# A change to a kernel

A Trainium2 kernel in raw Bass. Each change is traced through the code before it is run; then its result is given, and at the end why.

## The inputs

From the reference program:

~~~python
D_MODEL = 1024
BATCH = 1
SEQ = 512
DEPTH = 4
N_MIXERS = 3
SB_HEAD_DIM = 128
SB_HEADS = D_MODEL // SB_HEAD_DIM
DIFF_HALF_DIM = 128
DIFF_HEADS = D_MODEL // (2 * DIFF_HALF_DIM)
MEM_HEAD_DIM = 64
MEM_HEADS = 4
MEM_LEN = 256
MEM_WIDTH = MEM_HEADS * MEM_HEAD_DIM
MIX_WIDTH = D_MODEL
IN_WIDTH = 3 * MIX_WIDTH + MEM_WIDTH
OUT_IN_WIDTH = MIX_WIDTH + MEM_WIDTH
CONV_WIDTH = 3
D_FF = -(-8 * D_MODEL // (3 * 256)) * 256
BLOCK_Q = 128
N_DIFF = (DEPTH + 1) // 3
N_CONV = DEPTH // 3
NORM_EPS = 1e-6
HEAD_NORM_EPS = 1e-5
LAMBDA_STD = 0.1
DEPTH_2 = 1
D_A = D_MODEL
SGU_CHUNK = 128
SGU_GROUPS = 8
RWKV_HEAD = 64
D_B = D_MODEL
N_HEADS_B = D_B // RWKV_HEAD
LORA_W = _lora_dim(1.8, 0.5)
LORA_A = _lora_dim(1.8, 0.5)
LORA_G = _lora_dim(0.6, 0.8)
C_B = 3 * D_B + LORA_W + LORA_A + LORA_G
P_TOTAL = 2 * D_A + C_B + 2 * D_MODEL
D_FF_2 = 4 * D_MODEL
LN_EPS = 1e-5
GN_EPS = 64e-5
_first_inputs = second_inputs
_narrow_inputs = second_inputs
def setup_inputs(seed=0):
    out = dict(first_inputs(seed))
    for name, value in second_inputs(seed + 1).items():
        if name != "x":
            out[name + "_2"] = value
    return out
def setup_inputs(seed=0):
    import zlib
    import numpy as np
    out = dict(_drawn_inputs(seed))
    spreads = {}
    factors = {}
    for name, (base, spread) in spreads.items():
        noise = np.random.default_rng([zlib.crc32(name.encode()), seed]).standard_normal(out[name].shape)
        drawn = base * np.exp(spread * noise) if base else spread * noise
        out[name] = __import__('jax').numpy.asarray(drawn.astype(out[name].dtype))
    for name, factor in factors.items():
        out[name] = (out[name] * factor).astype(out[name].dtype)
    return out
~~~

## The kernel

This version passes the check below. Parts that the changes do not touch are left out, as marked.

~~~python
import math
from contextlib import ExitStack
import numpy as np
import concourse.bass as bass
from concourse import mybir
F32 = mybir.dt.float32
F32R = mybir.dt.float32r
ALU = mybir.AluOpType
ACT = mybir.ActivationFunctionType
AX = mybir.AxisListType
S_ = 512
D = 1024
KT = D // 128
# ... lines 14 to 27 left out
K_END = 2565
# ... lines 29 to 52 left out
class Tally:
    def __init__(self, handle):
        self.handle, self.n, self.value, self.counted = handle, 0, {}, False
    def up(self, *keys, by=1):
        self.n += by
        for k in keys:
            self.value[k] = self.n
        return self.handle, by
    def at(self, key):
        return self.handle, self.value[key] if self.counted else 0
    def now(self):
        return self.handle, self.n
class Nothing:
    def then_inc(self, sem, by):
        return self
class Engine:
    def __init__(self, e):
        self.e, self.passed, self.table = e, {}, None
    def wait_ge(self, sem, value):
        if self.e is not None and self.passed.get(id(sem), 0) < value:
            self.passed[id(sem)] = value
            self.e.wait_ge(sem, value)
    def mm(self, out, l, r, start, stop, skip=False):
        return self.e.matmul(out, l, r, start=start, stop=stop, skip_group_check=skip) if self.e else Nothing()
    def tp(self, out, in_, ident):
        return self.e.transpose(out, in_, ident) if self.e else Nothing()
    def act(self, out, in_, func, scale=1.0, bias=0.0, accum=None):
        if not self.e:
            return Nothing()
        table = TABLES.get(func)
        if table and table != self.table:
            self.table = table
            if table == EXPSET:
                self.e.preload_act_table_set(EXPSET)
        if func == ACT.Copy:
            return self.e.activation(out, in_, func, scale=scale)
        return self.e.activation(out, in_, func, bias=bias, scale=scale, accum_out=accum)
    def tt(self, out, a, b, op):
        return self.e.tensor_tensor(out, a, b, op) if self.e else Nothing()
# ... lines 92 to 95 left out
    def stt(self, out, a, s, b, op0, op1):
        return self.e.scalar_tensor_tensor(out=out, in0=a, scalar=s, in1=b, op0=op0, op1=op1) if self.e else Nothing()
    def cp(self, out, in_):
        return self.e.tensor_copy(out, in_) if self.e else Nothing()
# ... lines 100 to 116 left out
    def dma(self, out, in_):
        return self.e.dma_start(out, in_) if self.e else Nothing()
# ... lines 119 to 124 left out
        for k0, kc, src, a0 in parts:
            j = -(-kc // -(-kc // (USZ // width)))
            self.parts += [(k0 + x, min(j, kc - x), src, a0 + x) for x in range(0, kc, j)]
        self.width, self.form, self.ntok, self.norm, self.bank, self.needs, self.gives, self.arg = (
            width, form, ntok, norm, bank, tuple(needs), tuple(gives), arg)
        self.lat, self.later, self.dve = lat, tuple(later), dve
class Step:
    def __init__(self, name, *args, pe=0.0, lat=0.0, far=3.0, act=0.0, dve=0.0, pool=0.0, wait=0.15, gap=0.1, hold=False, needs=(),
                 gives=(), group=None, last=False):
        self.name, self.args, self.pe, self.lat, self.far, self.needs, self.gives = name, args, pe, lat, far, tuple(needs), tuple(gives)
        self.parts, self.wait, self.gap, self.hold = (act, dve, pool), wait, gap, hold
        self.group, self.last = group, last
def job_steps(job, grain=2):
    out = []
    for cg in range(job.c0, job.c0 + job.ncols, job.width):
# ... lines 140 to 143 left out
        for pi, (k0, kc, src, a0) in enumerate(job.parts):
            for mi in range(tiles):
                for ka in range(0, kc, grain):
# ... lines 147 to 149 left out
                    out.append(Step("mm", job, cg, pi, mi, ka, kb, pe=cols * (kb - ka), group=(job.name, cg, pi), last=last,
                                    needs=job.needs if cg == job.c0 and pi == 0 else job.later if pi else (),
                                    lat=job.lat if end else 0.0, act=tiles / 2 * 1.75 if end and job.form == "N" else 1.05 if mi == 0 and ka == 0 and grain > 1 else 0.0,
                                    dve=1.25 if mi == 0 and ka == 0 and not end else job.dve * tiles if end and job.form == "T" else 0.0,
                                    gives=job.gives if end and cg + job.width >= job.c0 + job.ncols else ()))
# ... lines 155 to 161 left out
def arrange(*chains, even=0):
    t, free, given, at, ready, holder, out = 0.0, [0.0] * 3, {}, [0] * len(chains), [0.0] * len(chains), None, []
    left = [sum(s.pe + s.lat for s in c) for c in chains]
    while any(i < len(c) for i, c in zip(at, chains)):
        best = None
        for n, c in enumerate(chains):
# ... lines 168 to 172 left out
            begin = max([t if s.pe else 0.0, ready[n]] + [given[x] for x in s.needs])
# ... lines 174 to 176 left out
        begin, _, n = best
# ... lines 178 to 199 left out
def stick_steps(l, heads, u):
    out = []
    for h in heads:
        out += [Step("stick_scores", l, h, u, pe=2.2, far=0.0, needs=[("qkv", l, h // 2)] + ([("head", l, h - 2)] if h > 1 else []),
                     gives=[("scored", l, h)])]
        for b in range(3):
            out += [Step("stick_log", l, h, u, b, far=0.0, act=(1.9, 1.9, 1.25)[b], gives=[("ln", l, h, b)])]
        for b in range(3):
            out += [Step("stick_plus", l, h, u, b, far=0.0, wait=0.0, dve=(0.7, 0.7, 0.42)[b], pool=(0.3, 0.55, 0.3)[b], needs=[("ln", l, h, b)],
                         gives=[("log", l, h, b)])]
        for b in range(3):
            out += [Step("stick_high", l, h, u, b, far=0.0, wait=0.0, act=(0.6, 0.6, 0.35)[b], needs=[("log", l, h, b)], gives=[("high", l, h, b)])]
        for b in range(3):
            out += [Step("stick_low", l, h, u, b, far=0.0, wait=0.0, dve=(0.69, 0.69, 0.42)[b], needs=[("high", l, h, b)],
                         gives=[("split", l, h, b)])]
        out += [Step("stick_sums", l, h, u, pe=2.6, far=0.0, act=1.4, pool=1.0, needs=[("split", l, h, b) for b in range(3)],
                     gives=[("exp", l, h)]),
                Step("stick_values", l, h, u, pe=2.2, far=0.0, act=0.6, dve=0.69, needs=[("exp", l, h)] + ([("mem", l)] if h >= 4 else []),
                     gives=[("head", l, h)])]
    return out
def diff_steps(l, heads, u):
    out = []
    for h in heads:
        def scores(q):
            w = 0.27 * (q + 1)
            return [Step("diff_scores", l, h, q, 0, u, pe=0.22 * (q + 1), dve=w + 0.4, needs=[("qkv", l, h)] if q == 3 else []),
                    Step("diff_scores", l, h, q, 1, u, pe=0.22 * (q + 1), far=0.0, dve=w + 0.4, gap=0.6 + 0.11 * (q + 1),
                         gives=[("exp", l, h, q)] + ([("scored", l, h)] if q == 0 else []))]
        def turn(q):
            return [Step("diff_probs", l, h, q, u, far=0.0, wait=0.0, dve=0.7 + 0.2 * (q + 1), needs=[("exp", l, h, q)], gives=[("probs", l, h, q)]),
# ... lines 230 to 234 left out
def mem_steps(l):
    out = []
    for n in range(4):
        out += [Step("mem_scores", l, n, pe=0.9, far=0.0, dve=1.6, gap=3.2, gives=[("mem_exp", l, n)], needs=[("mq", l)] if n == 0 else []),
                Step("mem_probs", l, n, far=0.0, wait=0.0, dve=1.8, needs=[("mem_exp", l, n)], gives=[("mem_probs", l, n)]),
# ... lines 240 to 268 left out
def conv_jobs(l):
# ... lines 270 to 272 left out
    for g in range(4):
        jobs.append(Job(("cc", l, g), W, l, D + 256 * g, 256, a, "conv_c", norm=2 * l, arg=g))
        jobs.append(Job(("ch", l, g), W, l, 2 * D + 256 * g, 256, a, "conv_h", norm=2 * l, arg=g))
        jobs.append(Job(("cb", l, g), W, l, 256 * g, 256, a, "conv_b", norm=2 * l, arg=g, needs=[("mem", l)] if g >= 2 else [],
                        gives=[("head", l, 2 * g), ("head", l, 2 * g + 1)]))
# ... lines 278 to 296 left out
def pair_steps(p, u):
# ... lines 298 to 307 left out
    out += [vec("rw_lora", pe=2.6, dve=1.75, wait=1.9), vec("rw_unit", dve=0.5, gap=0.8, gives=[("kk2", p)])]
# ... lines 309 to 326 left out
    for ck in range(8):
        out += [vec("rw_step_a", ck, pe=0.25, dve=0.29, hold=True), vec("rw_step_b", ck, pe=0.6, dve=0.29, wait=-0.25, hold=True,
                                                                        lat=0.0 if ck < 7 else 1.2)]
    out += [vec("rw_out", pe=0.9, dve=0.75, gap=0.8, hold=True), Step("rw_var", p, u, pe=0.9, lat=1.6),
            vec("rw_end", dve=2.3, gives=[("end", p)])]
    return out
def held_jobs():
    W, a = ("w_in_2", 0), [(0, KT, "a", 0)]
    return [Job("held_v", W, "s", D, D, a, "held_v", form="N", norm=9, arg=0),
            Job("held_u", W, "s", 0, D, a, "held", norm=9, arg=8),
            Job("held_b", W, "s", C_GATE + D, D, a, "held", norm=9, arg=16),
            Job("held_a", W, "s", C_GATE, D, a, "held", norm=9, arg=24, gives=[("held",)])]
def mix_jobs(name, Wp, src, needs, later):
    return [Job((name, "mix", mp), (Wp, 0), "s", 256 * mp, 256, [(0, KT, src, 0)], "mix_" + name, norm=9, arg=mp,
                needs=needs, later=later, bank=[6, 7] if mp % 2 == 0 else [0, 1]) for mp in range(4)]
def the_order():
    stages = []
    def stage(ring, *chains, even=0):
        stages.append((ring, arrange(*chains, even=even)))
    order_mem = [Step("load_mem")]
    for l in range(DEPTH):
        W = ("w_mem_kv", l)
# ... lines 349 to 355 stand in the diff
        norm = [Step("norm", 2 * l, pe=2.5, lat=4.0)]
        if KINDS[l] == 2:
            jobs = conv_jobs(l) + out_jobs(l)
            ring, sides = [0, 1, 2, 3], [mem_steps(l)]
        else:
            jobs = qkv_jobs(l) + out_jobs(l)
            steps, n = (stick_steps, 8) if KINDS[l] == 0 else (diff_steps, 4)
# ... lines 363 to 365 left out
        cut = next(i for i, s in enumerate(both) if s.name == "mm" and s.args[0].name == ("out", l, 1))
# ... lines 367 to 370 left out
        stage([0, 1, 2, 3], main[:8] + [Step("norm", 2 * l + 1, pe=2.5, lat=4.0)] + main[8:])
    stage([0], [Step("norm", 8), Step("first_end")])
# ... lines 373 to 375 left out
    stage([0, 1, 2, 3], lora[:8] + [Step("norm", 9)] + lora[8:])
    pairs = [[s for p in range(u, 8, 2) for s in pair_steps(p, u)] for u in range(2)]
    side = [Step("load_v", needs=[("end", 6)])]
    side += [Step("rw_store", p, far=0.0, dve=0.62, wait=0.7, hold=p == 7, needs=[("end", p)], gives=[("o", p)]) for p in range(8)]
# ... lines 380 to 400 left out
    for ring, steps in stages:
        turn, later = 0, []
        for s in steps:
# ... lines 404 to 411 left out
            if key not in unit:
# ... lines 413 to 415 left out
                order += [("split_high", unit[key] + AHEAD), ("split_low", unit[key] + AHEAD - 1)]
# ... lines 417 to 425 left out
                later = [("evict", job, cg, tile[2], bank[tile])]
# ... lines 427 to 431 left out
FLAT = [(0, 0, 512), (1, 512, 512), (2, 1024, 256)]
class Semaphores:
    def __init__(self, new):
        self.all = []
        def t(name):
# ... lines 437 to 442 stand in the diff
        self.x_spill, self.x_back, self.sgu_w_in, self.sgu_in = t("x_spill"), t("x_back"), t("sgu_w_in"), t("sgu_in")
        self.out = t("out")
        self.held_out = [t(f"held_out{i}") for i in range(2)]
        self.held_in, self.gate_in = [t(f"held_in{i}") for i in range(2)], [t(f"gate_in{i}") for i in range(4)]
        self.v_in, self.scan_in = [t(f"v_in{q}") for q in range(4)], t("scan_in")
        self.lora_in = [t(f"lora_in{u}") for u in range(2)]
        self.product, self.turned, self.meansq, self.attended = t("product"), t("turned"), t("meansq"), t("attended")
        self.rw_product = [t(f"rw_product{u}") for u in range(2)]
        self.weight_hi, self.norm_hi, self.square, self.rstd = t("weight_hi"), t("norm_hi"), t("square"), t("rstd")
        self.act_evict, self.act_attn, self.act_value, self.act_turn = t("act_evict"), t("act_attn"), t("act_value"), t("act_turn")
        self.rw_act = [t(f"rw_act{u}") for u in range(2)]
        self.weight_lo, self.norm_lo, self.evict, self.operand_lo = t("weight_lo"), t("norm_lo"), t("evict"), t("operand_lo")
        self.dve_attn, self.dve_value = t("dve_attn"), t("dve_value")
        self.rw_dve = [t(f"rw_dve{u}") for u in range(2)]
        self.zeros, self.square_sum, self.gated, self.diagonal = t("zeros"), t("square_sum"), t("gated"), t("diagonal")
# ... lines 458 to 460 left out
class Kernel:
    def __init__(self, d, m, P, sems, order, plan):
        self.d, self.m, self.P, self.S, self.order, self.plan = d, m, P, sems, order, plan
        self.c, self.v, self.st = m["c"], m["v"], m["st"]
        self.ident = m["c"][:, K_IDENT:K_IDENT + 128]
    def bank(self, b):
        return self.P[:, b, :]
    def const(self, k, n=128):
# ... lines 469 to 476 left out
    def operand(self, src):
        m = self.m
        if src in ("a", "mo", "sgu"):
            return m["aH"], m["aL"]
        if src == "mix":
            return m["mixH"], m["mixL"]
        if src == "mem":
            return m["memH"], m["memL"]
# ... lines 485 to 489 left out
def tensor_program(e, K):
    m, P, S, c = K.m, K.P, K.S, K.c
    ident, bank = K.ident, K.bank
    freed = {}
    def take(*banks):
        for b in banks:
            if b in freed:
                tally, key = freed[b]
                e.wait_ge(*tally.at(key))
    def load_mem():
# ... lines 500 to 519 stand in the diff
                e.wait_ge(*S.x_in[q].at(0))
            b = 4 + k % 2
            take(b)
            for i in range(4):
                t = e.tp(P[:, b, 128 * i:128 * i + 128], m["xn"][:, i, 128 * k:128 * k + 128], ident)
            t.then_inc(*S.turned.up(("x", k)))
            freed[b] = (S.evict, ("x", 0, k))
    def mm(job, cg, pi, mi, ka, kb, u, b):
        hi, lo = K.weights(u)
        k0, kc, src, a0 = job.parts[pi]
        H, L = K.operand(src)
        last_part = pi == len(job.parts) - 1
        if pi == 0 and ka == 0 and (job.form == "T" or mi % 2 == 0):
            take(b)
# ... lines 534 to 537 left out
        for k in range(ka, kb):
            if src == "a":
                e.wait_ge(*S.norm_lo.at((job.norm, k0 + k)))
            elif src == "mem":
                e.wait_ge(*S.norm_lo.at(("mem", k0 + k)))
            elif src == "mix" or src == "mo":
                e.wait_ge(*S.dve_value.at((job.l, k0 + k)))
            else:
                e.wait_ge(*S.operand_lo.at((src, job.l, k0 + k)))
# ... lines 547 to 574 left out
        freed[6] = freed[7] = (S.rstd, (n, "read"))
    def mem_norm():
        accm = m["memT"][:, 0, :]
        e.wait_ge(*S.const_in.at(0))
        e.wait_ge(*S.square_sum.at(("mem", KT - 1)))
        take(6, 7)
        e.mm(P[:, 7, 0:256], K.const(K_MEAN), accm, True, True)
        for q in range(2):
            t = e.mm(P[:, 6, q:q + 1], accm[:, 128 * q:128 * q + 128], K.const(K_MEAN, 1), True, True)
        t.then_inc(*S.meansq.up("mem"))
        freed[6] = freed[7] = (S.rstd, ("mem", "read"))
    def mem_lambda():
        e.wait_ge(*S.evict.at("lambda"))
        take(5)
        e.mm(P[:, 5, 0:2], K.const(K_ONES), K.st[:, 0:2], True, True).then_inc(*S.meansq.up("lambda"))
        freed[5] = (S.rstd, "lambda")
    def mem_scores(l, n):
# ... lines 592 to 595 left out
        for q in range(2):
            tok = 256 * (n % 2) + 128 * q
            for h in range(2):
                rows = slice(64 * h, 64 * h + 64)
                t = e.mm(P[:, 5 + h, 256 * q:256 * q + 256], m["mq"][rows, ht, tok:tok + 128], km[rows, 256 * ht:256 * ht + 256],
                         True, True)
        t.then_inc(*S.attended.up(("mem_scores", l, n)))
        freed[5] = freed[6] = (S.act_attn, ("mem_exp", l, n))
    def mem_turn(l, n):
        e.wait_ge(*S.dve_attn.at(("mem_probs", l, n)))
# ... lines 606 to 661 left out
        freed[B] = (S.dve_value, (l, h))
# ... lines 663 to 676 left out
        freed[b] = (S.act_attn, ("turned", l, h, q))
# ... lines 678 to 695 left out
        freed[b] = (S.act_attn, ("mean_read", l, h))
# ... lines 697 to 750 left out
    def rw_gram(p, u, n):
        A, js = m["rw"][u], ((2, 1), (0, 2))[n]
        src = (A["aa"], A["S2"])[n]
# ... lines 754 to 756 left out
        for ck in range(8):
            for h in range(2):
                rows = slice(64 * h, 64 * h + 64)
# ... lines 760 to 764 left out
    def rw_first(p, u):
        A = m["rw"][u]
        take(3 * u, 3 * u + 1)
        for ck in range(8):
            for h in range(2):
                rows, x = slice(64 * h, 64 * h + 64), ck % 2
# ... lines 771 to 855 left out
    def rw_step_a(p, u, ck):
        A, x, q = m["rw"][u], ck % 2, ck // 2
        rows, cs = slice(64 * x, 64 * x + 64), slice(64 * ck, 64 * ck + 64)
# ... lines 859 to 868 left out
    def rw_step_b(p, u, ck):
        A, x, q = m["rw"][u], ck % 2, ck // 2
        rows = slice(64 * x, 64 * x + 64)
# ... lines 872 to 886 left out
    def rw_out(p, u):
# ... lines 888 to 890 left out
        e.mm(bank(3 * u), K.const(K_BONES), m["rw"][u]["r"], True, True).then_inc(*S.rw_product[u].up((p, "mean")))
        rw_free(u, 0, S.rw_dve[u], (p, "centred"))
    def rw_var(p, u):
        e.wait_ge(*S.rw_act[u].at((p, "squared")))
        take(3 * u)
        e.mm(bank(3 * u), K.const(K_BONES), m["rw"][u]["k"], True, True).then_inc(*S.rw_product[u].up((p, "var")))
        rw_free(u, 0, S.rw_act[u], (p, "var_read"))
    def sgu_turn():
        e.wait_ge(*S.sgu_w_in.at(0))
        for b in range(2):
            take(4 + b)
            for i in range(4):
                t = e.tp(P[:, 4 + b, 128 * i:128 * i + 128], m["wsn"][:, 4 * b + i, :], ident)
            t.then_inc(*S.turned.up(("ws", b)))
            freed[4 + b] = (S.evict, ("ws", b))
    def sgu_mix(g):
# ... lines 907 to 909 left out
        take(b)
# ... lines 911 to 915 left out
        freed[b] = (S.evict, ("sgu_s", g))
    def finish():
        for k in range(KT):
            b = k % 4
            e.wait_ge(*S.evict.at(("y", k)))
            take(b)
            for q in range(4):
# ... lines 923 to 929 stand in the diff
                rw_first=rw_first, rw_level_a=rw_level_a, rw_level_b=rw_level_b, rw_level_c=rw_level_c, rw_init=rw_init,
                rw_solve=rw_solve, rw_start=rw_start, rw_step_a=rw_step_a, rw_step_b=rw_step_b, rw_out=rw_out, rw_var=rw_var, sgu_turn=sgu_turn,
                sgu_mix=sgu_mix, finish=finish, mm=mm)
    for name, *args in K.order:
        if name in todo:
            todo[name](*args)
def scalar_program(e, K):
    m, P, S, c, v, st = K.m, K.P, K.S, K.c, K.v, K.st
    bank = K.bank
    eps = lambda j: c[:, K_EPS + j:K_EPS + j + 1]
    def split_high(u):
        if u >= len(K.plan):
            return
        s, n = u % NSLOT, K.plan[u][2] * K.plan[u][4]
        e.wait_ge(*S.weights_in[s].at(u))
        if u >= NSLOT:
            e.wait_ge(*S.product.at(("unit", u - NSLOT)))
        e.act(m["hi"][s][:, 0:n], m["raw"][s][:, 0:n], ACT.Copy).then_inc(*S.weight_hi.up(u))
    def norm_tile(n, k):
# ... lines 949 to 955 left out
        if k == 0:
            e.act(m["acc"][:, :], x, ACT.Square).then_inc(*S.square.up((n, k)))
        else:
            if k > 2:
                e.wait_ge(*S.square_sum.at((n, k - 2)))
            e.act((m["sq"][:, :], m["scr"][:, 3, :])[k % 2], x, ACT.Square).then_inc(*S.square.up((n, k)))
# ... lines 962 to 997 stand in the diff
        e.act(R, o, ACT.Ln, 1.0, eps(0)).then_inc(*S.rstd.up())
        first = S.rstd.now()
        e.act(rc, oc, ACT.Ln, 1.0, eps(0)).then_inc(*S.rstd.up((key, "read")))
        second = S.rstd.now()
        e.wait_ge(*first)
# ... lines 1003 to 1007 left out
    def mem_norm():
        e.wait_ge(*S.const_in.at(0))
        e.act(m["cR"][:, :], c[:, K_NTRI:K_NTRI + 256], ACT.Copy).then_inc(*S.act_evict.up("signs"))
        rsqrt2("mem", m["memT"][:, 1, :], P[:, 7, 0:256], st[:, 6:8], P[:, 6, 0:2])
    def mem_lambda():
        e.wait_ge(*S.meansq.at("lambda"))
        e.act(st[:, 2:4], P[:, 5, 0:2], ACT.Exp).then_inc(*S.rstd.up("lambda"))
    def evict(job, cg, tile, b):
        o, key, post = bank(b), (job.name, cg, tile), job.post
        mt = (cg - (0 if job.post in ("add", "x") else job.c0)) // 128 + tile
        if post == "memv":
            kv = m["kvs"][:, job.arg % 2, :]
            e.wait_ge(*S.product.at(key))
            e.wait_ge(*S.rstd.at("mem"))
# ... lines 1022 to 1090 left out
    def mem_scores(l, h):
# ... lines 1092 to 1108 left out
    def stick_log(l, h, u, n):
# ... lines 1110 to 1115 left out
        e.wait_ge(*S.act_attn.now())
# ... lines 1117 to 1237 left out
    def rw_out(p, u):
# ... lines 1239 to 1243 left out
        e.act(A["k"], A["r"], ACT.Square).then_inc(*mine.up((p, "squared")))
    def rw_var(p, u):
# ... lines 1246 to 1248 left out
        e.wait_ge(*mine.now())
# ... lines 1250 to 1275 left out
    def sgu_inverse():
# ... lines 1277 to 1279 left out
        e.wait_ge(*S.act_turn.now())
        e.act(a[:, :, 2], a[:, :, 2], ACT.Exp, -0.5).then_inc(*S.act_turn.up("ln"))
    def finish():
        for k in range(KT):
            e.wait_ge(*S.turned.at(("y", k)))
            e.act(m["y"][:, :, 128 * k:128 * k + 128], bank(k % 4).rearrange("p (q n) -> p q n", q=4), ACT.Copy
                  ).then_inc(*S.act_evict.up(("y", k)))
    todo = dict(load_mem=load_mem, load_x=load_x, norm=norm, mem_norm=mem_norm, mem_lambda=mem_lambda, mem_scores=mem_scores, mem_turn=mem_turn,
# ... lines 1288 to 1292 left out
                sgu_inverse=sgu_inverse, sgu_mix=sgu_mix, finish=finish, split_high=split_high, evict=evict)
    for name, *args in K.order:
        if name in todo:
            todo[name](*args)
def vector_program(e, K):
    m, P, S, c, v, st = K.m, K.P, K.S, K.c, K.v, K.st
# ... lines 1299 to 1301 left out
    def split_low(u):
        if u >= len(K.plan) or u < AHEAD and u < S.weight_lo.n:
            return
        s, n = u % NSLOT, K.plan[u][2] * K.plan[u][4]
        e.wait_ge(*S.weight_hi.at(u))
        e.tt(m["lo"][s][:, 0:n], m["raw"][s][:, 0:n], m["hi"][s][:, 0:n].bitcast(F32), ALU.subtract).then_inc(*S.weight_lo.up(u))
    def norm_low(n, k):
        gc = GAIN[n]
        if gc is not None:
            e.wait_ge(*S.norm_hi.at((n, k)))
# ... lines 1312 to 1328 stand in the diff
            e.cp(m["x"][:, k, :], bank(4 + k % 2)).then_inc(*S.evict.up(("x", 0, k)))
            written[k] = ("x", 0, k)
        if k:
            norm_low(0, k - 1)
    def mem_norm():
        e.wait_ge(*S.evict.at("rows"))
        e.tt(st[:, 0:1], v[:, 104:105], v[:, 105:106], ALU.mult)
        e.tt(st[:, 1:2], v[:, 106:107], v[:, 107:108], ALU.mult).then_inc(*S.evict.up("lambda"))
    def mem_lambda():
        e.wait_ge(*S.const_in.at(0))
        e.wait_ge(*S.rstd.at("lambda"))
        e.tt(st[:, 4:5], st[:, 3:4], st[:, 2:3], ALU.subtract).then_inc(*S.evict.up())
        e.wait_ge(*S.evict.now())
        e.ts(st[:, 4:5], st[:, 4:5], -lam0, None, ALU.add)
        e.ts(v[:, 108:110], v[:, 108:110], 1.0 - lam0, None, ALU.mult).then_inc(*S.evict.up("lambda set"))
    def evict(job, cg, tile, b):
        o, key, post, R = bank(b), (job.name, cg, tile), job.post, m["R"][:, :]
        mt = (cg - (0 if job.post in ("add", "x") else job.c0)) // 128 + tile
# ... lines 1347 to 1349 left out
        if post == "memk":
            e.wait_ge(*S.rstd.at("mem"))
            if job.arg >= 2:
                e.wait_ge(*S.kv_out[job.arg - 2].at(0))
            e.tt(m["kvs"][:, job.arg % 2, MEM * mt:MEM * mt + MEM], o[:, 0:MEM], m["memT"][:, 1, :], ALU.mult).then_inc(*S.evict.up(key))
# ... lines 1355 to 1382 left out
        elif post == "conv_h":
# ... lines 1384 to 1388 left out
            e.wait_ge(*S.evict.now())
            e.ts(y, u[:, 2:514], v[:, 80 + ch:81 + ch], None, ALU.mult).then_inc(*S.dve_attn.up())
            e.wait_ge(*S.dve_attn.now())
            e.stt(y, u[:, 1:513], v[:, 72 + ch:73 + ch], y, ALU.mult, ALU.add).then_inc(*S.dve_attn.up())
            e.wait_ge(*S.dve_attn.now())
            e.stt(y, u[:, 0:512], v[:, 64 + ch:65 + ch], y, ALU.mult, ALU.add).then_inc(*S.dve_attn.up(("conv", job.l, ch)))
        elif post == "conv_b":
# ... lines 1396 to 1399 left out
            e.tt(m["mixL"][:, ch, :], y, m["mixH"][:, ch, :].bitcast(F32), ALU.subtract).then_inc(*S.dve_value.up((job.l, ch)))
# ... lines 1401 to 1403 left out
        elif post in ("ffn_up", "ffn2"):
# ... lines 1405 to 1408 left out
            else:
                e.wait_ge(*S.rstd.at(job.norm))
                e.tt(w, o, R, ALU.mult).then_inc(*S.evict.up(key))
                e.wait_ge(*S.evict.now())
                e.stt(y, w, 0.0, w, ALU.max, ALU.mult).then_inc(*S.evict.up(("y",) + key))
            e.wait_ge(*S.act_turn.at(key))
            e.tt(m["bL"][:, f % 16, :], y, m["bH"][:, f % 16, :].bitcast(F32), ALU.subtract).then_inc(*S.operand_lo.up(("b", job.l, f)))
# ... lines 1416 to 1424 left out
        elif post == "shift":
# ... lines 1426 to 1430 left out
            e.wait_ge(*S.evict.now())
            e.ts(A[name], tmp, v[:, 256 + 8 * j + p:257 + 8 * j + p], None, ALU.mult).then_inc(*S.rw_dve[u].up())
            e.wait_ge(*S.rw_dve[u].now())
# ... lines 1434 to 1444 left out
        elif post == "mix_a":
# ... lines 1446 to 1449 left out
            e.wait_ge(*S.evict.now())
# ... lines 1451 to 1459 left out
    def mem_scores(l, h):
# ... lines 1461 to 1465 left out
    def mem_probs(l, h):
# ... lines 1467 to 1599 left out
    def rw_first(p, u):
# ... lines 1601 to 1605 left out
        e.wait_ge(*mine.now())
# ... lines 1607 to 1609 left out
        e.wait_ge(*mine.now())
# ... lines 1611 to 1629 left out
    def rw_solve(p, u):
        A, mine = m["rw"][u], S.rw_dve[u]
        e.wait_ge(*S.rw_product[u].at((p, "WT")))
        for x in range(2):
            e.cp(parity(A["lwd"], x), q8(P[:, 3 * u + 1 + x, 0:256])).then_inc(*mine.up((p, "WT", x)))
        e.memset(A["St"][:, :], 0.0).then_inc(*mine.up((p, "S", 0)))
    def rw_step_a(p, u, ck):
        A, q, rows = m["rw"][u], ck // 2, slice(64 * (ck % 2), 64 * (ck % 2) + 64)
        e.wait_ge(*S.rw_product[u].at((p, "Y", ck)))
        e.tt(A["Y"][rows, :].rearrange("p (h f) -> p h f", h=2), P[rows, 3 * u + 1:3 * u + 3, 256:320],
             A["cs"].rearrange("p (h q f) -> p h q f", h=2, f=64)[rows, ::1 - 2 * (ck % 2), q, :], ALU.add).then_inc(*S.rw_dve[u].up((p, "Y", ck)))
# ... lines 1641 to 1646 left out
    def rw_out(p, u):
        A, mine = m["rw"][u], S.rw_dve[u]
        e.wait_ge(*S.rw_product[u].at((p, "O", 7)))
        e.cp(parity(A["r"], 1), q8(P[:, 3 * u + 2, 0:256])).then_inc(*mine.up((p, "O1")))
        e.wait_ge(*S.rw_product[u].at((p, "mean")))
        e.stt(A["r"], bank(3 * u), -1.0 / 64, A["r"], ALU.mult, ALU.add).then_inc(*mine.up((p, "centred")))
    def rw_end(p, u):
        A, mine = m["rw"][u], S.rw_dve[u]
        e.wait_ge(*S.rw_act[u].at((p, "inv")))
        e.stt(A["r"], A["r"], K.vec(6, p), A["k"], ALU.mult, ALU.mult).then_inc(*mine.up())
        e.wait_ge(*mine.now())
        e.stt(A["r"], A["r"], K.vec(7, p), A["v"], ALU.add, ALU.add).then_inc(*mine.up())
        e.wait_ge(*mine.now())
        e.wait_ge(*S.x_spill.at(0))
        e.tt(m["o"][:, p, :], A["r"], A["g"], ALU.mult).then_inc(*mine.up((p, "o")))
    def rw_store(p):
# ... lines 1663 to 1665 left out
        e.tt(m["bL"][:, p, :], m["o"][:, p, :], m["bH"][:, p, :].bitcast(F32), ALU.subtract).then_inc(*S.operand_lo.up(("rw", "s", p)))
    def sgu_turn():
        up = c[:, K_UP:K_UP + 128].unsqueeze(1).to_broadcast([128, 4, 128])
        for b in range(2):
            e.wait_ge(*S.turned.at(("ws", b)))
            e.tt(m["wsT"][:, 4 * b:4 * b + 4, :], bank(4 + b).rearrange("p (g i) -> p g i", g=4), up, ALU.mult
                 ).then_inc(*S.evict.up(("ws", b)))
    def sgu_stats(q):
# ... lines 1674 to 1678 left out
        e.wait_ge(*S.evict.now())
        e.aggr(ag, bs).then_inc(*S.evict.up(("aggr", q)))
    def sgu_norm(q, j):
# ... lines 1682 to 1684 left out
        e.stt(y, y, ag[:, 0:1], m["lnw"][:, n], ALU.subtract, ALU.mult).then_inc(*S.evict.up())
        e.wait_ge(*S.act_turn.at("ln"))
        e.wait_ge(*S.evict.now())
        e.stt(y, y, rs, m["lnb"][:, n], ALU.mult, ALU.add).then_inc(*S.evict.up(("ln", q, j)))
# ... lines 1689 to 1699 left out
    def sgu_low(g):
        e.wait_ge(*S.act_turn.at(("sgu", g)))
        e.tt(m["aL"][:, g, :], (m["acc"], m["sq"])[g % 2][:, :], m["aH"][:, g, :].bitcast(F32), ALU.subtract
             ).then_inc(*S.operand_lo.up(("sgu", "s", g)))
    def finish():
        e.wait_ge(*S.rstd.at(11))
        for k in range(KT):
# ... lines 1707 to 1713 stand in the diff
                rw_level_b=rw_level_b, rw_level_c=rw_level_c, rw_solve=rw_solve, rw_step_a=rw_step_a, rw_step_b=rw_step_b,
                rw_out=rw_out, rw_end=rw_end, rw_store=rw_store, sgu_turn=sgu_turn, sgu_stats=sgu_stats,
                sgu_norm=sgu_norm, sgu_mix=sgu_mix, finish=finish, split_low=split_low, evict=evict)
    for name, *args in K.order:
        if name in todo:
            todo[name](*args)
def pool_program(e, K):
    m, S = K.m, K.S
    R = m["R"][:, :]
    def square_sum(n, k, acc, sq):
        e.wait_ge(*S.square.at((n, k)))
# ... lines 1725 to 1727 left out
    def load_mem():
        e.memset(m["rows"][:, :, :], 0.0).then_inc(*S.zeros.up("rows"))
        for k in range(1, KT):
            square_sum("mem", k, m["memT"][:, 0, :], m["memT"][:, k, :])
    def load_x(k):
# ... lines 1733 to 1739 left out
        mt = (cg - (0 if job.post in ("add", "x") else job.c0)) // 128 + tile
# ... lines 1741 to 1766 left out
    todo = dict(load_mem=load_mem, load_x=load_x, first_end=first_end, evict=evict, stick_plus=stick_plus, stick_sums=stick_sums)
    for name, *args in K.order:
        if name in todo:
            todo[name](*args)
def sync_program(e, K):
    m, d, S = K.m, K.d, K.S
    def fetch(u):
        if u < len(K.plan):
# ... lines 1775 to 1778 left out
            e.dma(m["raw"][s][:, 0:n].rearrange("p (k n) -> p k n", n=w),
                  d[W[0]][W[1], k0 * 128:(k0 + kc) * 128, c0:c0 + w].rearrange("(k p) n -> p k n", p=128)
                  ).then_inc(*S.weights_in[s].up(u, by=16))
    def split_low(u):
        if u > 2:
            fetch(u + NSLOT)
    def load_mem():
        xs = d["x"][0].rearrange("(t p) d -> p t d", p=128)
        e.dma(m["c"][:, 0:128], d["const"][:, 0:128]).then_inc(*S.ident_in.up(0, by=16))
        e.dma(m["memn"][:, :, :], d["mem"][0].rearrange("(t p) d -> p t d", p=128)).then_inc(*S.mem_in.up(0, by=16))
# ... lines 1789 to 1799 stand in the diff
        e.dma(d["kv"][l], m["kvs"][:, l % 2, :]).then_inc(*S.kv_out[l].up(0, by=16))
    def reload(l):
        e.dma(m["kv"][:, :, :].rearrange("p a n -> p (a n)"), d["kv"][l]).then_inc(*S.kv_in.up(l, by=16))
    def mem_first():
        for l in range(DEPTH):
            e.wait_ge(*S.kv_out[l].at(0))
        reload(0)
    def mem_values(l, h):
        if h == 0 and l == KINDS.index(1) + 1:
            e.wait_ge(*S.attended.at(("turn", l - 1, 2, 0)))
            e.dma(m["c"][:, K_SCAN:K_SCAN + 512], d["const"][:, K_SCAN:K_SCAN + 512]).then_inc(*S.scan_in.up(0, by=16))
# ... lines 1811 to 1813 left out
    def first_end():
        for k in range(KT):
            e.wait_ge(*S.evict.at(("x", 9, k)))
        e.dma(d["spill"].rearrange("p (k n) -> p k n", n=S_), m["x"][:, :, :]).then_inc(*S.x_spill.up(0, by=16))
    def rw_begin(p, u):
# ... lines 1819 to 1823 left out
        e.dma(lw[0:64, 0, :], d["w_lora_w_2"][0, :, here]).then_inc(*S.lora_in[u].up(by=16))
        e.dma(lw[64:128, 0, :], d["a_lora_w_2"][0, :, here]).then_inc(*S.lora_in[u].up(by=16))
        e.dma(lw[:, 1, :], d["g_lora_w_2"][0, 0:128, here]).then_inc(*S.lora_in[u].up(by=16))
        e.dma(lw[0:32, 2, :], d["g_lora_w_2"][0, 128:160, here]).then_inc(*S.lora_in[u].up(p, by=16))
    def evict(job, cg, tile, b):
        if job.post == "held_v":
            i = 2 * (cg - D) // 256 + tile
            e.wait_ge(*S.act_evict.at((job.name, cg, tile)))
            e.dma(d["held_v"][:, 2 * tile:2 * tile + 2, cg - D:cg - D + 256], m["hold"][i % 2].rearrange("p (j n) -> p j n", j=2)
                  ).then_inc(*S.held_out[i % 2].up(i, by=16))
        elif job.post == "held":
            i = job.arg + (cg - job.c0) // 128 + tile
            e.wait_ge(*S.evict.at((job.name, cg, tile)))
            e.dma(d["held"][i - 8], m["hold"][i % 2]).then_inc(*S.held_out[i % 2].up(i, by=16))
# ... lines 1838 to 1841 left out
    def load_v():
# ... lines 1843 to 1845 left out
        for q in range(4):
            e.dma(m["vg"][:, q, :], d["held_v"][:, q, :]).then_inc(*S.v_in[q].up(0, by=16))
    def load_u(g):
# ... lines 1849 to 1853 left out
        e.dma(m["hold"][g % 2], d["held"][g]).then_inc(*S.held_in[g % 2].up(g, by=16))
# ... lines 1855 to 1857 left out
    def load_gate(i):
# ... lines 1859 to 1869 left out
        e.dma(m["scr"][:, i % 4, :], d["held"][8 + i]).then_inc(*S.gate_in[i % 4].up(i, by=16))
    def sgu_load():
        e.wait_ge(*S.rw_dve[1].at((7, "o")))
        e.dma(m["wsn"][:, :, :], d["sgu_w_2"][0].rearrange("g i j -> i g j")).then_inc(*S.sgu_w_in.up(0, by=16))
        e.dma(m["lnw"][:, :], d["sgu_ln_w_2"][0:1, :].to_broadcast([128, D])).then_inc(*S.sgu_in.up(by=16))
        e.dma(m["lnb"][:, :], d["sgu_ln_b_2"][0:1, :].to_broadcast([128, D])).then_inc(*S.sgu_in.up(by=16))
        e.dma(m["sb"][0:1, :], d["sgu_b_2"].rearrange("a g i -> a (g i)")).then_inc(*S.sgu_in.up(0, by=16))
# ... lines 1877 to 1882 left out
    def load_x_back():
        for k in range(KT):
            e.wait_ge(*S.operand_lo.at(("rw", "s", k)))
        e.dma(m["x"][:, :, :], d["spill"].rearrange("p (k n) -> p k n", n=S_)).then_inc(*S.x_back.up(0, by=16))
    def finish():
        o = d["out"][0].rearrange("(t p) d -> p t d", p=128)
        for k in range(1, KT, 2):
            e.wait_ge(*S.act_evict.at(("y", k)))
            e.dma(o[:, :, 128 * k - 128:128 * k + 128], m["y"][:, :, 128 * k - 128:128 * k + 128]).then_inc(*S.out.up(k, by=16))
        e.wait_ge(*S.out.now())
    todo = dict(load_mem=load_mem, mem_store=mem_store, mem_first=mem_first, mem_values=mem_values, first_end=first_end,
# ... lines 1894 to 1898 left out
def memory_map(nc):
    pos = [(int(nc.sbuf_base) + 63) // 64 * 64]
    m = {}
    def at(name, shape, dt=F32, off=None):
        n = 4 * int(np.prod(shape))
        o = pos[0] if off is None else off
        if off is None:
            pos[0] += (n + 63) // 64 * 64
        m[name] = nc.alloc_sbuf_tensor_at(name, [128] + list(shape), dt, offset=o)
        return o
# ... lines 1909 to 1917 left out
    big = at("bH", [16, S_], F32R)
    bL = at("bL", [16, S_], F32R)
    cc = at("c", [K_END])
    at("v", [384])
    at("st", [48])
# ... lines 1923 to 1926 left out
    at("sq", [S_])
    at("scr", [4, S_])
    ex = pos[0]
    exn = int(nc.sbuf_usable_end) // 64 * 64 - ex
    at("xn", [4, D], off=big)
    at("memn", [2, D], off=big + 16384)
    at("memT", [KT, MEM], off=big + 24576)
    at("rows", [3, 128], off=big + 32768)
    at("memH", [KT, MEM], F32R, off=big + 40960)
    at("memL", [KT, MEM], F32R, off=big + 49152)
    at("kvs", [2, 1024], off=big + 57344)
    at("mixH", [8, S_], F32R, off=big)
    at("mixL", [8, S_], F32R, off=big + 16384)
    at("mp", [4, 256], off=big + 16384 + 8192)
    at("mpT", [2, S_], off=big + 16384 + 12288)
    at("q", [4, S_], off=big + 32768)
    at("k", [4, S_], off=big + 40960)
    at("vn", [2, 4, 256], off=big + 49152)
    at("mq", [2, S_], off=big + 57344)
# ... lines 1946 to 1951 left out
    at("ds1", [2, S_], off=big + 61440)
# ... lines 1953 to 1965 left out
        at(n, sh, off=r[0])
# ... lines 1967 to 1995 left out
def second_order_program(nc, d):
    m = memory_map(nc)
    order, plan = the_order()
    with ExitStack() as ctx:
        psum = ctx.enter_context(nc.psum_tensor("P", [128, 8, 512], F32))
        S = Semaphores(lambda name: ctx.enter_context(nc.semaphore(name)))
        K = Kernel(d, m, psum, S, order, plan)
# ... lines 2003 to 2025 left out
def kernel(**inputs):
# ... lines 2027 to 2036 left out
    d["const"] = nc.dram_tensor("const_dram", c.shape, F32, kind="ExternalInput").ap()
# ... lines 2038 to 2045 left out
~~~

## The check

Each version is built for the chip and then run in the instruction-level simulator with its race detector on. The run must end, and the outputs must be finite and agree with the reference within bounds. A version can fail by a data race, a semaphore race, a deadlock, NaN or inf, wrong values, a read of memory that it has not written, or a refusal by the build. The simulator fills memory that was never written with NaN and refuses most reads of bytes that still belong to an earlier tile.

## Change 1, to the kernel above

~~~diff
--- before.py
+++ after.py
@@ -349,7 +349,7 @@
         order_mem += job_steps(Job(("memk", l), W, l, 0, 256, [(0, KT, "mem", 0)], "memk", norm="mem", arg=l))
         order_mem += job_steps(Job(("memv", l), W, l, 256, 256, [(0, KT, "mem", 0)], "memv", form="N", ntok=2, norm="mem", arg=l))
         order_mem += [Step("mem_store", l)]
-    load = [Step("begin", lat=12.0)] + [Step("load_x", k, pe=0.45, lat=1.5) for k in range(KT + 1)]
+    load = [Step("begin", lat=13.0), Step("turn_rows", pe=0.35, lat=1.0)] + [Step("load_x", k, pe=0.45, lat=1.5) for k in range(KT + 1)]
     stage([0, 1, 2, 3], load, order_mem[:9] + [Step("mem_norm")] + order_mem[9:13] + [Step("mem_lambda")] + order_mem[13:])
     stage([0], [Step("mem_first")])
     for l in range(DEPTH):
@@ -437,6 +437,7 @@
             self.all.append(Tally(new(name)))
             return self.all[-1]
         self.ident_in, self.rows_in, self.mem_in, self.const_in = t("ident_in"), t("rows_in"), t("mem_in"), t("const_in")
+        self.gain_in = t("gain_in")
         self.x_in = [t(f"x_in{q}") for q in range(4)]
         self.weights_in = [t(f"weights_in{s}") for s in range(NSLOT)]
         self.kv_out, self.kv_in = [t(f"kv_out{l}") for l in range(DEPTH)], t("kv_in")
@@ -500,20 +501,19 @@
         e.wait_ge(*S.ident_in.at(0))
         e.wait_ge(*S.mem_in.at(0))
         for k in range(KT):
-            if k == KT - 1:
-                turn_rows()
-                take(0)
-            b = (1 + k) % 8
+            b = 4 + k // 2
             for i in range(2):
-                t = e.tp(P[:, b, 128 * i:128 * i + 128], m["memn"][:, i, 128 * k:128 * k + 128], ident)
-            t.then_inc(*S.turned.up(("mem", k)))
-            freed[b] = (S.norm_lo, ("mem", k))
+                t = e.tp(P[:, b, 256 * (k % 2) + 128 * i:256 * (k % 2) + 128 * i + 128], m["memn"][:, i, 128 * k:128 * k + 128], ident)
+            if k % 2:
+                t.then_inc(*S.turned.up(("mem", k)))
+                freed[b] = (S.norm_lo, ("mem", k))
     def turn_rows():
         e.wait_ge(*S.rows_in.at(0))
+        take(5)
         for i in range(3):
-            t = e.tp(P[:, 0, 128 * i:128 * i + 128], m["rows"][:, i, :], ident)
+            t = e.tp(P[:, 5, 128 * i:128 * i + 128], m["rows"][:, i, :], ident)
         t.then_inc(*S.turned.up("rows"))
-        freed[0] = (S.evict, "rows")
+        freed[5] = (S.evict, "rows")
     def load_x(k):
         if k < KT:
             for q in range(4):
@@ -923,7 +923,7 @@
                 t = e.tp(P[:, b, 128 * q:128 * q + 128], m["x"][:, k, 128 * q:128 * q + 128], ident)
             t.then_inc(*S.turned.up(("y", k)))
             freed[b] = (S.act_evict, ("y", k))
-    todo = dict(load_mem=load_mem, load_x=load_x, norm=norm, mem_norm=mem_norm, mem_lambda=mem_lambda, mem_scores=mem_scores,
+    todo = dict(load_mem=load_mem, turn_rows=turn_rows, load_x=load_x, norm=norm, mem_norm=mem_norm, mem_lambda=mem_lambda, mem_scores=mem_scores,
                 mem_turn=mem_turn, mem_values=mem_values, stick_scores=stick_scores, stick_sums=stick_sums, stick_values=stick_values,
                 diff_scores=diff_scores, diff_turn=diff_turn, diff_values=diff_values, diff_mean=diff_mean,
                 rw_lora=rw_lora, rw_square=rw_square, rw_turn_v=rw_turn_v, rw_decay=rw_decay, rw_turn=rw_turn, rw_gram=rw_gram,
@@ -962,36 +962,20 @@
         if gc is not None and not k:
             high()
     def load_mem():
-        rows, d = m["rows"], K.d
-        e.wait_ge(*S.zeros.at("rows"))
-        def put(t, r, src, n=128):
-            k = src.shape[0] // n
-            e.dma(rows[r:r + k, t, 0:n], src.rearrange("(r p) -> r p", p=n)).then_inc(*S.rows_in.up(0, by=16))
-        put(0, 88, d["g_mem"])
-        put(0, 0, d["g_mix"].rearrange("a n -> (a n)"))
-        put(0, 32, d["g_ffn"].rearrange("a n -> (a n)"))
-        put(0, 64, d["conv_w"].rearrange("a j n -> (a j n)"))
-        put(0, 96, d["g_final"])
-        for j, n in enumerate(("lam_q1", "lam_k1", "lam_q2", "lam_k2")):
-            put(0, 104 + j, d[n][0])
-        put(0, 108, d["g_diff_head"][0])
-        for j, n in enumerate(("g_mix_2", "w0_2", "a0_2", "k_k_2", "k_a_2", "r_k_2", "ln_x_w_2", "ln_x_b_2", "g_ffn_2")):
-            put(1, 8 * j, d[n][0])
-        put(1, 72, d["g_final_2"])
-        for j in range(2):
-            put(2, 32 * j, d["shift_b_2"][0, j, 0:26 * 128])
-            put(2, 32 * j + 26, d["shift_b_2"][0, j, 26 * 128:3360], 32)
+        e.dma(v[:, 88:96], K.d["g_mem"].rearrange("(k p) -> p k", p=128)).then_inc(*S.gain_in.up(0, by=16))
         split_high(0)
-        e.wait_ge(*S.evict.at("rows"))
+        e.wait_ge(*S.gain_in.at(0))
         for k in range(KT):
-            o = P[:, (1 + k) % 8, 0:256]
-            e.wait_ge(*S.turned.at(("mem", k)))
+            o = P[:, 4 + k // 2, 256 * (k % 2):256 * (k % 2) + 256]
+            e.wait_ge(*S.turned.at(("mem", k | 1)))
             e.act(m["memH"][:, k, :], o, ACT.Copy, v[:, 88 + k:89 + k]).then_inc(*S.norm_hi.up(("mem", k)))
-            e.act(m["memT"][:, k, :], o, ACT.Square).then_inc(*S.square.up(("mem", k)))
-            if k in (1, 3):
-                split_high(1 + k // 2)
+            if k in (3, 5):
+                split_high(k // 2)
+        for k in range(KT):
+            e.act(m["memT"][:, k, :], P[:, 4 + k // 2, 256 * (k % 2):256 * (k % 2) + 256], ACT.Square).then_inc(*S.square.up(("mem", k)))
     def load_x(k):
         if k < KT:
+            e.wait_ge(*S.evict.at("rows"))
             norm_tile(0, k)
     def rsqrt2(key, R, o, rc, oc):
         e.wait_ge(*S.meansq.at(key))
@@ -1312,17 +1296,21 @@
             e.stt(m["aL"][:, k, :], m["x"][:, k, :], v[:, gc + k:gc + k + 1], m["aH"][:, k, :].bitcast(F32), ALU.mult, ALU.subtract
                   ).then_inc(*S.norm_lo.up((n, k)))
     def load_mem():
-        e.wait_ge(*S.turned.at("rows"))
-        e.cp(v[:, :], P[:, 0, 0:384]).then_inc(*S.evict.up("rows"))
+        split_low(0)
+        e.wait_ge(*S.gain_in.at(0))
         for k in range(KT):
-            o, g = P[:, (1 + k) % 8, 0:256], v[:, 88 + k:89 + k]
-            if k == 2:
-                split_low(0)
             e.wait_ge(*S.norm_hi.at(("mem", k)))
-            e.wait_ge(*S.square.at(("mem", k)))
-            e.stt(m["memL"][:, k, :], o, g, m["memH"][:, k, :].bitcast(F32), ALU.mult, ALU.subtract).then_inc(*S.norm_lo.up(("mem", k)))
+            o = P[:, 4 + k // 2, 256 * (k % 2):256 * (k % 2) + 256]
+            if k % 2:
+                e.wait_ge(*S.square.at(("mem", k)))
+            e.stt(m["memL"][:, k, :], o, v[:, 88 + k:89 + k], m["memH"][:, k, :].bitcast(F32), ALU.mult, ALU.subtract
+                  ).then_inc(*S.norm_lo.up(("mem", k)))
         split_low(1)
         split_low(2)
+    def turn_rows():
+        e.wait_ge(*S.turned.at("rows"))
+        e.cp(v[:, 0:88], P[:, 5, 0:88])
+        e.cp(v[:, 96:384], P[:, 5, 96:384]).then_inc(*S.evict.up("rows"))
     def load_x(k):
         if k < KT:
             e.wait_ge(*S.turned.at(("x", k)))
@@ -1707,7 +1695,7 @@
             x = m["x"][:, k, :]
             e.wait_ge(*S.evict.at(written[k]))
             e.stt(x, x, v[:, 200 + k:201 + k], m["R"][:, :], ALU.mult, ALU.mult).then_inc(*S.evict.up(("y", k)))
-    todo = dict(load_mem=load_mem, load_x=load_x, mem_norm=mem_norm, mem_lambda=mem_lambda, mem_scores=mem_scores, mem_probs=mem_probs,
+    todo = dict(load_mem=load_mem, turn_rows=turn_rows, load_x=load_x, mem_norm=mem_norm, mem_lambda=mem_lambda, mem_scores=mem_scores, mem_probs=mem_probs,
                 mem_values=mem_values, stick_plus=stick_plus, stick_low=stick_low, stick_values=stick_values, diff_scores=diff_scores,
                 diff_probs=diff_probs, diff_mean=diff_mean, first_end=first_end, rw_lora=rw_lora, rw_unit=rw_unit,
                 rw_norm=rw_norm, rw_key=rw_key, rw_bonus=rw_bonus, rw_decay=rw_decay, rw_scale=rw_scale, rw_gram=rw_gram, rw_first=rw_first, rw_level_a=rw_level_a,
@@ -1789,11 +1777,31 @@
         fetch(0)
         fetch(1)
         fetch(2)
-        e.dma(m["c"][:, 128:K_END], d["const"][:, 128:K_END]).then_inc(*S.const_in.up(0, by=16))
         for q in range(4):
             e.dma(m["xn"][:, q, :], xs[:, q, :]).then_inc(*S.x_in[q].up(0, by=16))
+        load_rows()
+        e.dma(m["c"][:, 128:K_END], d["const"][:, 128:K_END]).then_inc(*S.const_in.up(0, by=16))
         for u in range(3, 7):
             fetch(u)
+    def load_rows():
+        rows = m["rows"]
+        e.wait_ge(*S.zeros.at("rows"))
+        def put(t, r, src, n=128):
+            k = src.shape[0] // n
+            e.dma(rows[r:r + k, t, 0:n], src.rearrange("(r p) -> r p", p=n)).then_inc(*S.rows_in.up(0, by=16))
+        put(0, 0, d["g_mix"].rearrange("a n -> (a n)"))
+        put(0, 32, d["g_ffn"].rearrange("a n -> (a n)"))
+        put(0, 64, d["conv_w"].rearrange("a j n -> (a j n)"))
+        put(0, 96, d["g_final"])
+        for j, n in enumerate(("lam_q1", "lam_k1", "lam_q2", "lam_k2")):
+            put(0, 104 + j, d[n][0])
+        put(0, 108, d["g_diff_head"][0])
+        for j, n in enumerate(("g_mix_2", "w0_2", "a0_2", "k_k_2", "k_a_2", "r_k_2", "ln_x_w_2", "ln_x_b_2", "g_ffn_2")):
+            put(1, 8 * j, d[n][0])
+        put(1, 72, d["g_final_2"])
+        for j in range(2):
+            put(2, 32 * j, d["shift_b_2"][0, j, 0:26 * 128])
+            put(2, 32 * j + 26, d["shift_b_2"][0, j, 26 * 128:3360], 32)
     def mem_store(l):
         e.wait_ge(*S.evict.at((("memk", l), 0, 1)))
         e.wait_ge(*S.act_evict.at((("memv", l), 256, 0)))
~~~

### Trace

1. The hunks, in order.
 - `load`: `begin` goes from lat 12 to 13, and a step `turn_rows` (pe 0.35, lat 1.0) is put before the `load_x` steps, in the same chain.
 - New semaphore `gain_in`.
 - Tensor `load_mem`: the eight memory tiles go to halves of banks 4 to 7, with `turned` and `freed` only on odd k. `turn_rows` becomes a step of its own on bank 5.
 - Tensor `todo` gains `turn_rows`.
 - Scalar `load_mem`: the row DMAs leave; one DMA of `g_mem` goes to `v[:, 88:96]`; copies come first and squares after. `load_x` waits for `evict` "rows".
 - Vector `load_mem`: the copy of rows leaves; `split_low(0)` comes first; the wait on `square` is only for odd k. A new `turn_rows` copies `v[:, 0:88]` and `v[:, 96:384]`.
 - Vector `todo` gains `turn_rows`.
 - Sync: x loads, then `load_rows`, then the rest of `c`, then units 3 to 6.

2. Memory transposes. k=0 writes bank 4 columns 0 to 255, k=1 bank 4 columns 256 to 511 and increments `turned`; k=4 and 5 use bank 6; k=6 and 7 use bank 7. Is a half read while the other is being written? Scalar waits `S.turned.at(("mem", k | 1))`: for k=0 the key is 1, for k=6 it is 7. All used keys are odd and exist. The PE writes in issue order by the Trainium skill's PSUM page, so the first half is also finished. Closed.

3. The gain. `e.dma(v[:, 88:96], K.d["g_mem"].rearrange("(k p) -> p k", p=128))` moves 1024 elements of 4 bytes. The shapes [128, 8] agree, and the issuer is ScalarE with no cast. Per engine that is 64 descriptors plus one, far below 65,535. The scattered last dimension is slow, and the skill's DMA page allows it as one descriptor per element. Any permission the builder wants would stand in left-out lines of `second_order_program`. Both readers wait `S.gain_in.at(0)`, value 16 after a single increment of 16. The two later copies of rows avoid columns 88 to 95. Closed as far as printed.

4. Scalar and vector on banks 4 to 7. Vector k=0 waits only `norm_hi` for 0, so its read of bank 4 can overlap scalar's copy of k=1 from bank 4. Both are reads of PSUM; no value is changed by either. The skill's PSUM page says that on the chip a ScalarE read with a VectorE read in one bank and quadrant also raises a collision. For k=1 vector waits for `square` 1, but scalar may then read bank 5 only, so odd tiles are apart. The even tiles are a possible bank conflict, if the checker counts read against read. Left as a lesser candidate.

5. Freeing the banks. `freed[b] = (S.norm_lo, ("mem", k))` on odd k: norm_lo for 3 follows vector's reads of tiles 2 and 3, and vector waited for `square` 3, which follows scalar's reads of both. So `take(5)` in `turn_rows` waits for all readers of bank 5. Closed.

6. Weight splits. Scalar runs `split_high(0)` before the tiles, 1 after k=3, 2 after k=5. Vector waits for `weight_hi` 0 first, and for 1 and 2 after its loop. Scalar waits for nothing of vector's inside its `load_mem`, so there is no cycle here.

7. Sync. `load_rows` waits for `zeros` "rows", pool's first instruction. The DMAs of `rows` go to big+32768, past memT's end at 24576+8192=32768. `rows_in` is incremented under one key 0, last value the full total. `const_in` is now later, but `mem_norm` on tensor and scalar waits for it. Units 0 to 2 precede the wait. Closed.

8. Who needs "rows", and where does its increment stand in program order? The only increment is vector's `turn_rows`: `e.cp(v[:, 96:384], P[:, 5, 96:384]).then_inc(*S.evict.up("rows"))`. Waiters are scalar `load_x`, behind `turn_rows` in its own chain, the tensor engine's next `take(5)` through `freed[5]`, behind its own `turn_rows`, and vector `mem_norm`: `e.wait_ge(*S.evict.at("rows"))`. The latter is a step of the other chain: `order_mem[:9] + [Step("mem_norm")] + order_mem[9:13] + [Step("mem_lambda")]`. Before the change the increment was inside vector `load_mem`, item 0 of that same chain, so it always preceded.

9. Does anything force `turn_rows` before `mem_norm`? These two Steps could be ordered across chains only through `needs` and `gives` (`[given[x] for x in s.needs]`). `Step("turn_rows", pe=0.35, lat=1.0)` has no gives, and `Step("mem_norm")` has no needs. So only model time decides.

10. Model times. Chain 0: `begin` ends with lat 13.0, so `turn_rows` is ready around 13. Chain 1: `load_mem` has pe 0 and lat 0. Items 1 to 8 are "mm" steps of `memk` for layer 0: with grain 2, 8 k-tiles and two 128-column tiles there are 2 × 4 = 8 steps, if the width is 256. The cost is `cols * (kb - ka)`; `cols` is in left-out lines. An estimate follows from three products of 256 columns at about 0.11 µs: 0.33 per k, 0.65 per step, about 5.2 for eight. `mem_norm` has no pe, so its begin is about 5, well before 13. The four steps to `mem_lambda` add about 2.6, near 8.

11. Could the scheduler hold chain 1 back? The selection lines are left out, but `begin = max([t if s.pe else 0.0, ready[n]] + ...)` is the time that is compared, and chain 1 is ready from 0. A list scheduler that left the PE empty for 13 units with ready work would defeat its purpose. The eight steps would need more than 1.6 units each to reach 13; a step of twice the columns would be about 1.3. So the order very probably has `mem_norm` and `mem_lambda` before `turn_rows`.

12. With that order, vector's stream is `load_mem`, ..., `mem_norm` wait on "rows", ..., `turn_rows`. The count comes from a pass that records all keys first (`self.value[key] if self.counted else 0`), so the wait carries the later value of `evict`. Vector alone raises that key and stands before it. Tensor closes a second loop: `mem_lambda` waits `S.evict.at("lambda")`, set by vector `mem_norm`, while tensor's `turn_rows` transposes lie behind it. Nothing else moves vector on.

13. Remaining places. The first copy in vector `turn_rows` has no increment; the second, behind it on a strict FIFO engine, signals. Scalar `load_x` waiting on "rows" is sound once vector reaches `turn_rows`. Bank 5 in `mem_lambda` is taken through `freed[5]`. No further fault.

14. Weighing. The deadlock follows from the new step's chain position and the time 13, with the unseen selection lines and `cols` as the remaining doubt. The overlapped reads of step 4 are possible but change no data. The forecast is that vector waits for ever in `mem_norm`.

Verdict before the run: it deadlocks (chance of passing: 31 in 100).

### Result

The version was refused by the build.

~~~text
ValueError: Your last dimension for in_g_mem_dram ap.ap=[[1, 128], [128, 8]] isn't contiguous! This results in O(n) DMAs for 1 element each. Fix or silence with `dma_start(..., allow_slow_non_contiguous=True)` or `with nc.allow_non_contiguous_dma(reason=...)`, which add [1, 1] padding
  line 2023, in _: scalar_program(Engine(e), K)
  line 1280, in scalar_program: todo[name](*args)
  line 965, in load_mem: e.dma(v[:, 88:96], K.d["g_mem"].rearrange("(k p) -> p k", p=128)).then_inc(*S.gain_in.up(0, by=16))
  line 118, in dma: return self.e.dma_start(out, in_) if self.e else Nothing()
~~~

## Trying a fix

The builder refuses the source of line 965. `K.d["g_mem"].rearrange("(k p) -> p k", p=128)` gives `[[1, 128], [128, 8]]`: 128 partitions at step 1, then 8 elements at step 128, so each descriptor would move one element. The change introduced this DMA; the old rows were contiguous runs. A repair can bring eight contiguous rows of 128 and turn them on the PE, still ahead of the full set of rows. A fourth zeroed tile of `rows` and bank 0 supply that without allowing a slow DMA. The new DMAs in `load_rows` keep contiguous rows. Behind the refusal stands the likely wait cycle of steps 8 to 12: vector `mem_norm` waits for "rows" ahead of `turn_rows`. The lambda products therefore go into `turn_rows`, and `mem_lambda` to the end of its chain.

~~~diff
--- before.py
+++ after.py
@@ -351,5 +351,6 @@
         order_mem += [Step("mem_store", l)]
     load = [Step("begin", lat=13.0), Step("turn_rows", pe=0.35, lat=1.0)] + [Step("load_x", k, pe=0.45, lat=1.5) for k in range(KT + 1)]
-    stage([0, 1, 2, 3], load, order_mem[:9] + [Step("mem_norm")] + order_mem[9:13] + [Step("mem_lambda")] + order_mem[13:])
+    load += [Step("mem_lambda")]
+    stage([0, 1, 2, 3], load, order_mem[:9] + [Step("mem_norm")] + order_mem[9:])
     stage([0], [Step("mem_first")])
     for l in range(DEPTH):
@@ -508,4 +509,7 @@
                 t.then_inc(*S.turned.up(("mem", k)))
                 freed[b] = (S.norm_lo, ("mem", k))
+        e.wait_ge(*S.gain_in.at(0))
+        e.tp(P[:, 0, 0:128], m["rows"][:, 3, :], ident).then_inc(*S.turned.up("gain"))
+        freed[0] = (S.evict, "gain")
     def turn_rows():
         e.wait_ge(*S.rows_in.at(0))
@@ -963,7 +967,8 @@
             high()
     def load_mem():
-        e.dma(v[:, 88:96], K.d["g_mem"].rearrange("(k p) -> p k", p=128)).then_inc(*S.gain_in.up(0, by=16))
+        e.wait_ge(*S.zeros.at("rows"))
+        e.dma(m["rows"][0:8, 3, :], K.d["g_mem"].rearrange("(r p) -> r p", p=128)).then_inc(*S.gain_in.up(0, by=16))
         split_high(0)
-        e.wait_ge(*S.gain_in.at(0))
+        e.wait_ge(*S.evict.at("gain"))
         for k in range(KT):
             o = P[:, 4 + k // 2, 256 * (k % 2):256 * (k % 2) + 256]
@@ -1297,6 +1302,7 @@
                   ).then_inc(*S.norm_lo.up((n, k)))
     def load_mem():
+        e.wait_ge(*S.turned.at("gain"))
+        e.cp(v[:, 88:96], P[:, 0, 0:8]).then_inc(*S.evict.up("gain"))
         split_low(0)
-        e.wait_ge(*S.gain_in.at(0))
         for k in range(KT):
             e.wait_ge(*S.norm_hi.at(("mem", k)))
@@ -1312,4 +1318,7 @@
         e.cp(v[:, 0:88], P[:, 5, 0:88])
         e.cp(v[:, 96:384], P[:, 5, 96:384]).then_inc(*S.evict.up("rows"))
+        e.wait_ge(*S.evict.at("rows"))
+        e.tt(st[:, 0:1], v[:, 104:105], v[:, 105:106], ALU.mult)
+        e.tt(st[:, 1:2], v[:, 106:107], v[:, 107:108], ALU.mult).then_inc(*S.evict.up("lambda"))
     def load_x(k):
         if k < KT:
@@ -1319,8 +1328,4 @@
         if k:
             norm_low(0, k - 1)
-    def mem_norm():
-        e.wait_ge(*S.evict.at("rows"))
-        e.tt(st[:, 0:1], v[:, 104:105], v[:, 105:106], ALU.mult)
-        e.tt(st[:, 1:2], v[:, 106:107], v[:, 107:108], ALU.mult).then_inc(*S.evict.up("lambda"))
     def mem_lambda():
         e.wait_ge(*S.const_in.at(0))
@@ -1696,5 +1701,5 @@
             e.wait_ge(*S.evict.at(written[k]))
             e.stt(x, x, v[:, 200 + k:201 + k], m["R"][:, :], ALU.mult, ALU.mult).then_inc(*S.evict.up(("y", k)))
-    todo = dict(load_mem=load_mem, turn_rows=turn_rows, load_x=load_x, mem_norm=mem_norm, mem_lambda=mem_lambda, mem_scores=mem_scores, mem_probs=mem_probs,
+    todo = dict(load_mem=load_mem, turn_rows=turn_rows, load_x=load_x, mem_lambda=mem_lambda, mem_scores=mem_scores, mem_probs=mem_probs,
                 mem_values=mem_values, stick_plus=stick_plus, stick_low=stick_low, stick_values=stick_values, diff_scores=diff_scores,
                 diff_probs=diff_probs, diff_mean=diff_mean, first_end=first_end, rw_lora=rw_lora, rw_unit=rw_unit,
@@ -1940,5 +1945,5 @@
     at("memn", [2, D], off=big + 16384)
     at("memT", [KT, MEM], off=big + 24576)
-    at("rows", [3, 128], off=big + 32768)
+    at("rows", [4, 128], off=big + 32768)
     at("memH", [KT, MEM], F32R, off=big + 40960)
     at("memL", [KT, MEM], F32R, off=big + 49152)
~~~

The gain now travels as eight contiguous rows, and `rows` ends at big+34816, below `memH` at big+40960. Scalar waits for vector's copy of the gain, which waits only for the PE. The lambda products follow the copy of the rows in program order, so the cycle is gone wherever the scheduler puts `mem_norm`. The risks are left-out lines that use bank 0 or the order of `mem_lambda`, and a check that counts two PSUM readers of one bank. A pass is more likely than not. Chance of passing: 73 in 100.

The patched version failed with a data race.

~~~text
PsumBankConflict: PSUM bank conflict (core 0): DVE READ(P) and the earlier Activation READ(P) both use PSUM bank 4, partitions 0-31, and nothing orders them: the earlier instruction is Activation instruction #4 and engine DVE is only synchronized with Activation instructions through #3. Two engines may not access one 2048-byte PSUM bank within the same 32-partition quadrant at the same time, reads included and whether or not their bytes overlap (here partitions 0-127 on Activation and 0-127 on DVE): the bank is one single-ported RAM per partition and the hardware does not arbitrate. On trn2 the NEFF runs to completion and NRT reports TRAINIUM_NC_ERROR_TYPE_PSUM_COLLISION (NRT_EXEC_COMPLETED_WITH_ERR, code 1004), a colliding read can return corrupted data and a colliding Activation or DVE write is mostly dropped; measured for every pairing of a PE write, an Activation read or write and a DVE read or write in one block, clean across quadrants and across banks. Order the two with a semaphore wait, or put them on different banks. (neuron-cc's scheduler fences such pairs, in a pass concou
~~~

### A second try, on top of the first

The build now accepts the gain; the first fault is gone and the conflict it hid shows, the one left open in step 4. DVE reads bank 4 while Activation instruction #4, an earlier read of bank 4, is unordered with it: DVE is synchronized only through #3. The message is cut at its end. Scalar copies both halves of bank 4 and squares them later. Vector at k=0 waits only for `norm_hi` 0, so neither the copy of k=1 nor the squares are ordered before its read. The change caused it with `if k % 2:` around the `square` wait and two tiles per bank. Banks 5 to 7 have the same slip at k=2, 4, 6. Vector must wait for the square of the bank's second tile, `k | 1`, before its first read.

~~~diff
--- before.py
+++ after.py
@@ -1308,6 +1308,5 @@
             e.wait_ge(*S.norm_hi.at(("mem", k)))
             o = P[:, 4 + k // 2, 256 * (k % 2):256 * (k % 2) + 256]
-            if k % 2:
-                e.wait_ge(*S.square.at(("mem", k)))
+            e.wait_ge(*S.square.at(("mem", k | 1)))
             e.stt(m["memL"][:, k, :], o, v[:, 88 + k:89 + k], m["memH"][:, k, :].bitcast(F32), ALU.mult, ALU.subtract
                   ).then_inc(*S.norm_lo.up(("mem", k)))
~~~

Square `k | 1` is scalar's last access to the bank of tile k, so every vector read in banks 4 to 7 now follows all scalar reads there, while scalar works on later banks only. Scalar waits for nothing of vector's after the gain, so no cycle appears, and `norm_lo` still frees each bank after its last reader. What remains is the left-out scheduling around `turn_rows` and the moved `mem_lambda`, where a further fault could still be hidden. Chance of passing: 77 in 100.

The patched version passed the check.

The patched version passes, so the two tries together cure both faults for the check; it was not run on a chip. Vector's first low part now waits for all eight copies and square 1, so the overlap of tile 0's low part with the copies goes. Squaring each pair right after its copies would not be enough alone, since vector's first read of a bank would still need the wait for the pair's second square. The moved lambda products and `mem_lambda` rest on left-out scheduler lines; no run tested them alone, so their need is not proven.

## Why change 1 failed

The builder's rule, stated by its message, is that a DMA view whose last dimension is not contiguous is refused unless the call or a context permits it. `self.e.dma_start(out, in_)` passes no such flag. The Trainium skill's DMA page says that a strided last dimension lowers to one descriptor per element and should be rearranged. The removed `put` lines loaded `g_mem` as "(r p) -> r p", contiguous rows, and the tensor engine turned them; that protected the passing kernel.

The second fault's rule is on the skill's PSUM page: two engines may not access one bank in one 32-partition quadrant at the same time, two reads included and whatever the columns. Before the change each memory tile had a bank of its own, and vector waited for `norm_hi` and `square` of that tile, scalar's only two reads of it. Two tiles to a bank made the tile's own waits too narrow.

On a chip. The build refuses this version, so no program exists and nothing reaches a chip.

The trace in hindsight. Step 3 went wrong. It quoted the failing line and counted its descriptors, then held that the DMA page "allows it as one descriptor per element". The page's rule is to rearrange, and the leave to build was assumed. The printed code gave a warning: `dma` passes no permission, and the old code loaded `g_mem` and the other vectors of `put` as rows and transposed them. The step's 64 descriptors plus one per engine do follow from 1024 elements over 16 engines, but that limit was not the question.

Step 4 found the second fault, the even tiles' shared banks, and left it as a lesser candidate; the first try's run reported it on bank 4. Steps 4 and 14 were wrong to hold that such reads change no data: the PSUM page says that on the chip colliding reads, ScalarE against VectorE included, mostly return wrong data. Step 4's "bank 5 only" is also too narrow, since scalar's squares can run on to banks 6 and 7, though the odd tiles still stay apart.

Steps 8 to 12 forecast a deadlock in vector `mem_norm`. The build stopped first, and both tries had already moved the wait, so that order was never run. The cycle remains likely, and step 11's order remains an estimate.

To carry over. When a change adds a DMA through a rearranged view, write out its [step, count] pairs: a last dimension that is not contiguous, such as [128, 8] here, is refused by this builder unless the call or a context gives the permission that the message names. When it packs two tiles into the same quadrants of one PSUM bank, widen each wait between two engines from the tile to the bank, reads against reads included.
